# A change to a kernel

A Trainium2 kernel in raw Bass. Each change is traced through the code before it is run; then its result is given, and at the end why.

## The inputs

From the reference program:

~~~python
D_MODEL = 1024
BATCH = 1
SEQ = 512
DEPTH = 1
DEC_BATCH = 8
DEC_SEQ = 1
PAST_LEN = 512
PAGE_SIZE = 128
SSD_HEADS = 16
SSD_HEAD_DIM = 64
SSD_WIDTH = SSD_HEADS * SSD_HEAD_DIM
SSD_GROUPS = 2
SSD_STATE = 128
SSD_CONV = 4
SSD_CONV_DIM = SSD_WIDTH + 2 * SSD_GROUPS * SSD_STATE
SSD_CHUNK = 128
SC_WIDTH = 512
SC_CONV = 3
SB_HEADS = 8
SB_HEAD_DIM = 64
SB_WIDTH = SB_HEADS * SB_HEAD_DIM
SB_BLOCK = 128
SB_BIAS_INIT = -6.0
N_BRANCHES = 3
D_FF = 2816
EPS = 1e-6
IN_SPLITS = (N_BRANCHES * D_MODEL, SSD_WIDTH, SSD_CONV_DIM, SSD_HEADS,
             SC_WIDTH, SC_WIDTH, SC_WIDTH, SB_WIDTH, SB_WIDTH, SB_WIDTH)
IN_COLS = sum(IN_SPLITS)
kernel_name = "hybrid_ssd_shortconv_stickbreaking_macaron_step"
~~~

The reference program's inputs, by name, type and shape:

~~~text
x_prompt: float32 [1, 512, 1024]
x_sample: float32 [8, 1, 1024]
cache_sb_k: float32 [1, 40, 128, 8, 64]
cache_sb_v: float32 [1, 40, 128, 8, 64]
page_table: int32 [8, 4]
state_ssd: float32 [1, 8, 16, 64, 128]
state_ssd_conv: float32 [1, 8, 3, 1536]
state_sc_conv: float32 [1, 8, 2, 512]
ffn1_norm: float32 [1, 1024]
ffn1_w_gate: float32 [1, 1024, 2816]
ffn1_w_up: float32 [1, 1024, 2816]
ffn1_w_down: float32 [1, 2816, 1024]
mix_norm: float32 [1, 1024]
w_in: float32 [1, 1024, 8720]
gate_bias: float32 [1, 3072]
ssd_conv_w: float32 [1, 4, 1536]
ssd_conv_b: float32 [1, 1536]
ssd_dt_bias: float32 [1, 16]
ssd_a_log: float32 [1, 16]
ssd_d: float32 [1, 16]
ssd_norm: float32 [1, 1024]
sc_conv_w: float32 [1, 3, 512]
sb_q_norm: float32 [1, 64]
sb_k_norm: float32 [1, 64]
sb_logit_bias: float32 [1, 8]
w_proj_a: float32 [1, 1024, 1024]
w_proj_b: float32 [1, 512, 1024]
w_proj_c: float32 [1, 512, 1024]
w_out: float32 [1, 1024, 1024]
ffn2_norm: float32 [1, 1024]
ffn2_w_gate: float32 [1, 1024, 2816]
ffn2_w_up: float32 [1, 1024, 2816]
ffn2_w_down: float32 [1, 2816, 1024]
~~~

## The kernel

This version passes the check below. Parts that the changes do not touch are left out, as marked.

~~~python
from contextlib import ExitStack
import concourse.bass as bass
from concourse import mybir
F32 = mybir.dt.float32
F32R = mybir.dt.float32r
I32 = mybir.dt.int32
ALU = mybir.AluOpType
ACT = mybir.ActivationFunctionType
AX_X = mybir.AxisListType.X
ds = bass.ds
P = 128
D = 1024
NP = 512
NS = 8
T = NP + NS
HALF = T // 2
DT = D // P
D_FF = 2816
FT = D_FF // P
EPS = 1e-6
HD = 64
SB_HEADS = 8
SB_T = SB_HEADS * HD // P
PAGES = 4
SSD_HEADS = 16
SSD_T = SSD_HEADS * HD // P
GROUPS = 2
GT = SSD_T // GROUPS
CH = NP // P
XBC_T = SSD_T + 2 * GROUPS
SC_T = 4
# ... lines 32 to 51 left out
SLOTS = 4
# ... lines 53 to 55 left out
U_ATT, O_ATT = U_DT + 1, O_DT + 1
U_GATE, O_GATE = U_ATT + 8 * SB_T, O_ATT + 8 * SB_T
# ... lines 58 to 65 left out
SCORE_AT = [0, 512, 1024, 896]
SCORE_W = [512, 384, 256, 128]
# ... lines 68 to 72 left out
        self.sem, self.n = sem, n
    def now(self, i, k=0):
        return self.n * i + (self.n + k + 1)
    def before(self, i, k=0):
# ... lines 77 to 79 left out
        self.eng, self.sem, self.n, self.step = eng, sem, 0, 0
# ... lines 81 to 89 left out
def build(nc, ins, outs):
    ctx = ExitStack()
    with ctx:
        def sb(name, shape, dt=F32):
            return ctx.enter_context(nc.sbuf_tensor(name, shape, dt))
        def sem(name):
            return ctx.enter_context(nc.semaphore(name))
        ARENA = 128 * 1024
# ... lines 98 to 112 left out
        after = sb("after", [P, P])
# ... lines 114 to 125 left out
        ps = ctx.enter_context(nc.psum_tensor("ps", [P, 8, 512], F32))
        flat = ps[:, :, :].rearrange("p b c -> p (b c)")
        def plan(at, *tenants):
            made = []
            for name, shape, dt in tenants:
                size = 4
                for n in shape[1:]:
                    size *= n
                made.append(nc.alloc_sbuf_tensor_at(name, shape, dt, offset=arena_at + at))
                at += (size + 31) // 32 * 32
            assert at <= ARENA, (tenants[0][0], at, ARENA)
            return made + [at]
        x, after_x = plan(0, ("x", [P, DT, T], F32))
        hid_hi, hid_lo, _ = plan(after_x, ("hid_hi", [P, FT, T], F32R), ("hid_lo", [P, FT, T], F32R))
        m_hi, m_lo, y_hi, y_lo, _ = plan(ARENA - 4 * T * 48, ("m_hi", [P, DT, T], F32R), ("m_lo", [P, DT, T], F32R),
                                         ("y_hi", [P, 16, T], F32R), ("y_lo", [P, 16, T], F32R))
        part, _ = plan(ARENA - 4 * T * 40, ("part", [P, DT, T], F32))
        gates, end_gates = plan(after_x, ("gates", [P, GATE_SLOTS, T], F32))
        assert end_gates <= ARENA - 4 * T * 48
        zs, yc, yb, xb, qdec, dt_t, la_t, end_branch = plan(
# ... lines 146 to 148 left out
        ysq, ysum, _ = plan(4 * T * (SSD_T + SB_T + SC_T), ("ysq", [P, 2, T], F32), ("ysum", [P, GROUPS, T], F32))
        qr, kr, vr, qh, kh, v_tok, zb, lg, spl, strict, _ = plan(
            end_branch, ("qr", [P, T], F32), ("kr", [P, T], F32), ("vr", [P, T], F32), ("qh", [P, T], F32),
            ("kh", [P, T], F32), ("v_tok", [P, CH, P], F32), ("zb", [P, 2, SCORES], F32),
            ("lg", [P, 2, SCORES], F32), ("spl", [P, 2, SCORES], F32), ("strict", [P, P], F32))
        pages, q_row, qb, zd, lgd, spd, end_sample = plan(
# ... lines 155 to 161 stand in the diff
            ("dt_tok", [P, CH, SSD_HEADS], F32), ("la_tok", [P, CH, SSD_HEADS], F32),
            ("cs_tok", [P, CH, SSD_HEADS], F32), ("to_end", [P, CH, SSD_HEADS], F32),
            ("ch_dec", [P, CH, SSD_HEADS], F32), ("cs_t", [SSD_HEADS, T], F32),
            ("sprev", [P, XBC_T, 3, NS], F32), ("scprev", [P, SC_T, 2, NS], F32), ("cdec", [P, XBC_T, NS], F32),
            ("ctmp", [P, XBC_T, NS], F32), ("dtda", [P, SSD_T, 2, NS], F32), ("dtda_t", [SSD_HEADS, 2, NS], F32),
            ("xdd", [P, SSD_T, NS], F32), ("bc_row", [2 * GROUPS * NS, P], F32))
        (b_tok, cb, xd, xde, hin, gbuf, csc, state, stmp, outer, bb, cbb, ydec, scx, sctail, end_ssd) = plan(
            end_branch, ("b_tok", [P, GROUPS, CH, P], F32), ("cb", [P, GROUPS, NP], F32),
            ("xd", [P, 2, CH, P], F32), ("xde", [P, CH, P], F32),
            ("hin", [P, CH + 1, P], F32), ("gbuf", [P, 2, NP], F32), ("csc", [P, 2, NP], F32),
            ("state", [P, 2, NS, P], F32), ("stmp", [P, NS, P], F32), ("outer", [P, NS, P], F32), ("bb", [P, NS, P], F32),
            ("cbb", [P, NS, P], F32), ("ydec", [P, NS], F32), ("scx", [P, 2 + T], F32),
# ... lines 174 to 179 left out
        bc_kept = nc.dram_tensor("bc_kept", (2 * GROUPS * NS, P), F32, kind="Internal").ap()
        q_kept = nc.dram_tensor("q_kept", (SB_T * NS, P), F32, kind="Internal").ap()
        gates_kept = nc.dram_tensor("gates_kept", (P, GATES, T), F32, kind="Internal").ap()
        row_e, row_s, row_l = sq[0:SSD_HEADS, :], sumsq[0:SSD_HEADS, :], cs_t[:, :]
# ... lines 184 to 214 left out
        def signal(name, n):
            signals.append(Signal(sem(name), n))
            return signals[-1]
# ... lines 218 to 239 left out
        pages_used = signal("pages_used", SLOTS)
        kq_ready = signal("kq_ready", SLOTS)
        gate_kept = [sem("gate_kept0"), sem("gate_kept1")]
        spd_ready = sem("spd_ready")
        zd_ready = sem("zd_ready")
        lgd_ready = sem("lgd_ready")
# ... lines 246 to 251 stand in the diff
        b_turned = sem("b_turned")
        b_tok_ready = sem("b_tok_ready")
        cb_made = sem("cb_made")
        cb_ready = sem("cb_ready")
        yc_sampled = sem("yc_sampled")
        bc_turned = sem("bc_turned")
        bc_row_ready = sem("bc_row_ready")
        bc_row_kept = sem("bc_row_kept")
# ... lines 260 to 265 stand in the diff
        cdec_conved = sem("cdec_conved")
        xdd_ready = sem("xdd_ready")
        ssd_written = sem("ssd_written")
        conv_ready = signal("conv_ready", SLOTS)
        xs_ready = signal("xs_ready", SLOTS)
        xs_turned = signal("xs_turned", 2)
# ... lines 272 to 311 left out
        def round_unit(u0, step, kt):
            s, r = u0 % STAGES, u0 % SPLITS
            nc.scalar.wait_ge(w_landed[s], 16 * (u0 // STAGES + 1) + 16 // STAGES * step)
            nc.scalar.wait_ge(unit_done, u0 + 1 + step)
            nc.scalar.activation(w_hi[:, r, 0:kt, :], stage[:, s, 0:kt, :], ACT.Copy).then_inc(hi_ready, 1)
        def rest_unit(u0, step, kt):
            s, r = u0 % STAGES, u0 % SPLITS
            nc.vector.wait_ge(hi_ready, u0 + 1 + step)
            nc.vector.tensor_tensor(w_lo[:, r, 0:kt, :], stage[:, s, 0:kt, :], w_hi[:, r, 0:kt, :].bitcast(F32),
                                    ALU.subtract).then_inc(unit_split, 1)
        def multiply_unit(u0, step, o0, ostep, kt, rhs, start=True, stop=True, ready=None):
# ... lines 323 to 327 left out
            for k in range(kt):
# ... lines 329 to 331 left out
                for n, (wt, v) in enumerate(((w_hi, hi), (w_hi, lo), (w_lo, hi))):
                    for h in range(2):
                        mm = nc.tensor.matmul(out[:, h, :], wt[:, r, k, :], v[:, h * HALF:(h + 1) * HALF],
                                              start=start and k == 0 and n == 0,
                                              stop=stop and k == kt - 1 and n == 2)
            mm.then_inc(unit_done, 1)
        def evac_buffer(g):
            return (silu, prod)[g % 2]
        def take_gate(u0, o0, g, step=0):
            nc.vector.wait_ge(gate_kept[g % 2], 16 * (g // 2 + 1) + 8 * step)
            wait_unit(nc.vector, u0, step)
            nc.vector.tensor_tensor(halves(evac_buffer(g)[:, :]), acc(o0), halves(rstd[:, :]), ALU.mult
                                    ).then_inc(acc_read, 1)
        def keep_gate(o0, g, step=0):
            wait_output(nc.scalar, o0, step)
            nc.scalar.dma_start(gates_kept[:, ds(step + g, 1), :], evac_buffer(g)[:, :].unsqueeze(1)
                                ).then_inc(gate_kept[g % 2], 16)
# ... lines 349 to 370 left out
        def _(sp):
# ... lines 372 to 393 left out
            with sp.Fori(0, SB_T) as t:
                for j in range(8):
                    load_unit(U_ATT + j, 8 * t, w["w_in"][:, :, ds(t * w_in_step[j] + w_in_att[j], P)], DT)
                    if j == 5:
                        sp.wait_ge(qk_normed.sem, qk_normed.now(t, 1))
                        sp.dma_start(outs["k_t"][:, ds(t, 1), :], kh[:, :].unsqueeze(1)).then_inc(kv_written, 16)
                        sp.dma_start(outs["v_t"][:, ds(t, 1), :], vr[:, :].unsqueeze(1)).then_inc(kv_written, 16)
# ... lines 401 to 417 left out
            sp.wait_ge(yc_ready.sem, yc_ready.now(SB_T - 1))
            sp.dma_start(sprev[:, :, :, :], ins["ssd_prev"]).then_inc(conv_in, 16)
            sp.dma_start(scprev[:, :, :, :], ins["sc_prev"]).then_inc(conv_in, 16)
            sp.wait_ge(kv_written, 32 * SB_T + 32)
# ... lines 422 to 431 left out
            with sp.Fori(0, NS // SLOTS) as i:
                for b in range(SLOTS):
                    sp.wait_ge(pages_used.sem, pages_used.now(NS // SLOTS - 1, b))
                    sp.wait_ge(pvd_done.sem, pvd_done.before(i, b))
# ... lines 436 to 439 left out
            sp.wait_ge(pvd_done.sem, pvd_done.now(NS // SLOTS - 1, SLOTS - 1))
            def state_ap(dram, t):
                return dram[0, :, 2 * t:2 * t + 2].rearrange("b e p n -> (e p) b n")
            def load_state(t):
                k = t % 2
                if t >= 2:
                    sp.wait_ge(state_written[k], 16 * (t // 2))
                    sp.wait_ge(sample_done.sem, sample_done.now(0, t - 2))
                sp.dma_start(state[:, k, :, :], state_ap(ins["state_ssd"], t)).then_inc(state_landed[k], 16)
            def load_bc(g, k):
                rows = bc_kept[(GROUPS * k + g) * NS:(GROUPS * k + g + 1) * NS, :]
                sp.dma_start((bb, cbb)[k][:, :, :].rearrange("p b n -> p (b n)"),
                             rows.rearrange("b n -> (b n)").partition_broadcast(P)).then_inc(bc_landed[k], 16)
            def load_next(n):
                if n < 3 * SC_T:
                    load_sc(n)
                elif n < 3 * SC_T + G_POST:
                    load_gate(GATES - G_POST + n - 3 * SC_T, first=U_POST - (GATES - G_POST))
            sp.wait_ge(bc_row_kept, 16)
            load_bc(0, 0)
            load_bc(0, 1)
            load_state(0)
            sp.dma_start(outs["ssd_conv_p"], xb[:, :, NP:NP + 3]).then_inc(out_written, 16)
            sp.dma_start(outs["ssd_conv_s"][:, :, 2, :], xb[:, :, 3 + NP:3 + T]).then_inc(out_written, 16)
            sp.wait_ge(conv_in, 32)
            sp.dma_start(outs["ssd_conv_s"][:, :, 0:2, :], sprev[:, :, 1:3, :]).then_inc(out_written, 16)
            sp.dma_start(outs["sc_conv_s"][:, :, 0, :], scprev[:, :, 1, :]).then_inc(out_written, 16)
            for t in range(SSD_T):
# ... lines 468 to 499 left out
        def _(act):
# ... lines 501 to 509 left out
            def inverse_rms(n):
# ... lines 511 to 515 left out
                nc.scalar.activation(rstd[:, :], rstd[:, :], ACT.Exp, scale=-0.5).then_inc(rstd_ready, 1)
            def ffn_a(n, u_a, o_a):
                def turn(a, i):
                    for j in range(4):
                        m = j // 2
                        h = 2 * i + (2 * a + m)
                        u, o = u_a + 4 * a + j, o_a + 4 * a + j
                        round_unit(u + 1, 4 * i, DT)
                        if a == 0 and j == 0:
                            inverse_rms(2 * (n - 1))
                            act.preload_act_table(ACT.Silu)
                        wait_output(act, o, 4 * i)
                        if j % 2 == 0:
                            nc.scalar.activation(silu[:, :], silu[:, :], ACT.Silu).then_inc(silu_ready, 1)
                        else:
                            nc.scalar.activation(hid_hi[:, ds(h, 1), :], prod[:, :].unsqueeze(1), ACT.Copy
                                                 ).then_inc(hid_hi_ready, 1)
# ... lines 533 to 555 left out
            with act.Fori(0, SB_T) as t:
                link.loop(t, 2 + 2 * 2 * 2)
                up = 8 * t
                def rms_inverse(k, dst):
# ... lines 560 to 562 left out
                    nc.scalar.activation(dst, dst, ACT.Exp, scale=-0.5).then_inc(qk_root.sem, 1)
# ... lines 564 to 570 left out
                def weights(e):
                    act.wait_ge(tail_taken.sem, tail_taken.now(t, e))
                    nc.scalar.activation(zb[:, e, :], zb[:, e, :], ACT.Exp).then_inc(w_exped.sem, 1)
# ... lines 574 to 588 left out
                round_unit(U_ATT + 7, up, DT)
                softplus_log(1)
                round_unit(U_ATT + 8, up, DT)
                weights(1)
            link.end(SB_T)
# ... lines 594 to 618 stand in the diff
            with act.Fori(0, NS // SLOTS) as i:
                for b in range(SLOTS):
                    pass_gate(G_PRE + b, SLOTS * i)
            act.wait_ge(zd_ready, 1)
            link(nc.scalar.activation(lgd[:, :, :, :], zd[:, :, :, :], ACT.Abs))
            link(nc.scalar.activation(lgd[:, :, :, :], lgd[:, :, :, :], ACT.Exp, scale=-1.0))
# ... lines 625 to 627 left out
            nc.scalar.activation(to_end[:, :, :], to_end[:, :, :], ACT.Exp).then_inc(prep_a, 1)
            nc.scalar.activation(ch_dec[:, :, :], flat[:, 7 * 512:7 * 512 + CH * SSD_HEADS].rearrange(
                "p (c h) -> p c h", c=CH), ACT.Exp).then_inc(prep_a, 1)
            keep_gate(O_GATE + G0_PREP, G0_PREP)
            act.wait_ge(wd_raw, 1)
            nc.scalar.activation(zd[:, :, :, :], zd[:, :, :, :], ACT.Exp).then_inc(wd_ready, 1)
# ... lines 634 to 640 left out
            def decays(t, e):
                act.wait_ge(seg_ready.sem, seg_ready.now(0, 2 * t + e))
                nc.scalar.activation(csc[:, e, :], ps[:, (6, 4)[e], :], ACT.Exp).then_inc(ecs_ready.sem, 1)
                nc.scalar.activation(gbuf[:, e, :], gbuf[:, e, :], ACT.Exp).then_inc(decay_ready.sem, 1)
# ... lines 645 to 647 left out
            with act.Fori(0, NS // SLOTS) as i:
                for b in range(SLOTS):
                    pass_gate(G0_V + b, SLOTS * i)
                    act.wait_ge(conv_ready.sem, conv_ready.now(i, b))
                    nc.scalar.activation(xb[:, ds(SLOTS * i + b, 1), 0:NP], (sq, sumsq)[b % 2][:, 0:NP].unsqueeze(1),
                                         ACT.Silu).then_inc(xs_ready.sem, 1)
# ... lines 654 to 690 left out
            for c in range(DT):
# ... lines 692 to 694 left out
                if c == 0:
                    act.preload_act_table_set("natural_log_exp_and_others")
                    for g in range(GROUPS):
# ... lines 698 to 700 left out
                        nc.scalar.activation(ysum[:, g, :], ysum[:, g, :], ACT.Exp, scale=-0.5).then_inc(yroot_ready, 1)
# ... lines 702 to 715 left out
        def _(dve):
# ... lines 717 to 735 left out
                def turn(a, i):
                    for j in range(4):
                        m = j // 2
                        h = 2 * i + (2 * a + m)
                        u, o = u_a + 4 * a + j, o_a + 4 * a + j
                        rest_unit(u + 1, 4 * i, DT)
                        if a == 0 and j == 0:
                            dve.wait_ge(rstd_ready, 2 * n - 1)
                        if j % 2 == 0:
                            wait_unit(dve, u, 4 * i)
                            scaled(halves(silu[:, :]), o).then_inc(acc_read, 1)
                        else:
                            dve.wait_ge(silu_ready, h + (1 + (n - 1) * FT))
                            link(nc.vector.tensor_tensor(silu[:, :], silu[:, :], rstd[:, :], ALU.mult))
                            wait_unit(dve, u, 4 * i)
                            nc.vector.tensor_tensor(halves(prod[:, :]), acc(o), halves(silu[:, :]), ALU.mult
                                                    ).then_inc(acc_read, 1)
                            dve.wait_ge(hid_hi_ready, h + (1 + (n - 1) * FT))
                            nc.vector.tensor_tensor(hid_lo[:, ds(h, 1), :], prod[:, :].unsqueeze(1),
                                                    hid_hi[:, ds(h, 1), :].bitcast(F32), ALU.subtract
                                                    ).then_inc(hid_ready, 1)
# ... lines 757 to 791 left out
            with dve.Fori(0, SB_T) as t:
# ... lines 793 to 802 left out
                def bias_z(e):
                    dve.wait_ge(scored.sem, scored.now(t, e))
                    for part in SCORE_PARTS:
                        nc.vector.tensor_scalar(zb[:, e, part], flat[:, 2048 + part.start:2048 + part.stop],
                                                sb_bias[:, ds(2 * t + e, 1)], None, ALU.add).then_inc(z_biased.sem, 1)
# ... lines 808 to 813 left out
                def softplus(e):
                    for n, part in enumerate(SCORE_PARTS):
                        dve.wait_ge(log_ready.sem, log_ready.now(t, 2 * e + n))
                        last = nc.vector.scalar_tensor_tensor(spl[:, e, part], zb[:, e, part], 0.0, lg[:, e, part],
# ... lines 818 to 868 left out
                nc.vector.tensor_copy(yc[:, ds(t, 1), 0:NP], ps[:, 7:8, :]).then_inc(yc_ready.sem, 1)
            link.end(SB_T)
            dve.wait_ge(q_turned, 1)
            nc.vector.tensor_copy(q_row[:, :], ps[0:SB_T * NS, 4, 0:P]).then_inc(q_row_ready, 1)
            dve.wait_ge(qk_normed.sem, qk_normed.now(SB_T - 1, 1))
            def pass_gate(g, step=0, first=(U_GATE, O_GATE)):
                rest_unit(first[0] + g + 1, step, DT)
                take_gate(first[0] + g, first[1] + g, g, step)
            def conv(dst, t):
                link(nc.vector.tensor_scalar(dst, xb[:, t, 0:NP], conv_w[:, 0, t:t + 1], conv_w[:, 4, t:t + 1],
                                             ALU.mult, ALU.add))
                for k in range(1, 4):
                    last = nc.vector.scalar_tensor_tensor(dst, xb[:, t, k:k + NP], conv_w[:, k, t:t + 1], dst,
                                                          ALU.mult, ALU.add)
                    if k < 3:
                        link(last)
# ... lines 885 to 907 stand in the diff
            def tap(k):
                return conv_w[:, k, :].unsqueeze(2).broadcast_to([P, XBC_T, NS])
            link(nc.vector.tensor_tensor(cdec[:, :, :], sprev[:, :, 0, :], tap(0), ALU.mult))
            for src, k in ((sprev[:, :, 1, :], 1), (sprev[:, :, 2, :], 2), (xb[:, :, 3 + NP:3 + T], 3)):
# ... lines 912 to 918 stand in the diff
                    dve.wait_ge(kq_ready.sem, kq_ready.now(i, b))
                    nc.vector.tensor_reduce(zd[:, :, ds(SLOTS * i + b, 1), :].rearrange("p g o h -> p (g o) h"),
                                            pages[:, b, :, :].rearrange("p g (h d) -> p g h d", d=HD), AX_X, ALU.add
                                            ).then_inc(pages_used.sem, 1)
            dve.wait_ge(pages_used.sem, pages_used.now(NS // SLOTS - 1, SLOTS - 1))
            nc.vector.tensor_tensor(zd[:, :, :, :].rearrange("p g b h -> p (g b) h"),
# ... lines 925 to 939 left out
            nc.vector.tensor_tensor(to_end[:, :, :], ps[:, 7, 0:CH * R].rearrange(tok, c=CH), cs_tok[:, :, :],
                                    ALU.subtract).then_inc(prep_d, 1)
            take_gate(U_GATE + G0_PREP, O_GATE + G0_PREP, G0_PREP)
            dve.wait_ge(taild_ready, 1)
            nc.vector.tensor_tensor(zd[:, :, :, :], zd[:, :, :, :],
                                    ps[:, 6, 0:PAGES * NS * SB_HEADS].rearrange("p (g b h) -> p g b h", g=PAGES, b=NS),
                                    ALU.subtract).then_inc(wd_raw, 1)
            pass_gate(G0_PREP + 1)
            dve.wait_ge(prep_p, 3)
            nc.vector.tensor_copy(cs_t[:, 0:NP], ps[0:R, 4, :]).then_inc(prep_d, 1)
            nc.vector.tensor_copy(dtda[:, :, :, :], ps[:, 5, 0:SSD_T * 2 * NS].rearrange(
                "p (t k b) -> p t k b", t=SSD_T, k=2)).then_inc(prep_d, 1)
            dve.wait_ge(prep_a, 9)
            dve.wait_ge(prep_d, 7)
            nc.vector.tensor_tensor(xdd[:, :, :], cdec[:, 0:SSD_T, :], dtda[:, :, 0, :], ALU.mult).then_inc(xdd_ready, 1)
            dve.wait_ge(bc_turned, 1)
# ... lines 956 to 961 stand in the diff
                    conved = (sq, sumsq)[b % 2][:, 0:NP].unsqueeze(1)
                    if b < 2:
                        dve.wait_ge(xs_ready.sem, xs_ready.before(i, b + 2))
                    else:
                        dve.wait_ge(xs_ready.sem, xs_ready.now(i, b - 2))
                    link(nc.vector.tensor_scalar(conved, xb[:, t, 0:NP], conv_w[:, 0, t], conv_w[:, 4, t], ALU.mult,
                                                 ALU.add))
                    for k in range(1, 4):
                        tap_ = nc.vector.scalar_tensor_tensor(conved, xb[:, t, k:k + NP], conv_w[:, k, t], conved,
                                                              ALU.mult, ALU.add)
# ... lines 972 to 993 stand in the diff
            gates_stored(dve, GATES - G_POST)
            dve.wait_ge(zs_ready, 1)
            def tile_xd(t):
                dve.wait_ge(xs_turned.sem, xs_turned.now(0, t))
                nc.vector.tensor_tensor(xd[:, t % 2, :, :].rearrange("p c (h d) -> p c h d", h=2),
                                        ps[:, 4, :].rearrange("p (c h d) -> p c h d", c=CH, h=2),
                                        dt_tok[:, :, 2 * t:2 * t + 2].unsqueeze(3).broadcast_to([P, CH, 2, HD]),
                                        ALU.mult).then_inc(xd_ready.sem, 1)
            def tile_states(t):
# ... lines 1003 to 1005 left out
                last = nc.vector.tensor_copy(hin[:, 1, :], ps[:, 5, 0:P])
                for c in range(1, CH):
                    link(last)
                    for e in range(2):
                        cols = slice(HD * e, HD * e + HD)
                        last = nc.vector.scalar_tensor_tensor(
                            hin[:, c + 1, cols], hin[:, c, cols], ch_dec[:, c, 2 * t + e:2 * t + e + 1],
                            ps[:, 5, P * c + HD * e:P * c + HD * e + HD], ALU.mult, ALU.add)
                last.then_inc(hin_ready.sem, 1)
            def head_seg(t, e):
                h = 2 * t + e
                dve.wait_ge(cs_spread.sem, cs_spread.now(0, h))
                for c in range(CH):
                    last = nc.vector.tensor_scalar(gbuf[:, e, P * c:P * c + P], ps[:, (6, 4)[e], P * c:P * c + P],
                                                   cs_tok[:, c, h:h + 1], 0.0, ALU.subtract, ALU.min)
                last.then_inc(seg_ready.sem, 1)
# ... lines 1022 to 1025 left out
            def tile_y(t):
# ... lines 1027 to 1029 left out
                nc.vector.tensor_tensor(zs[:, t, 0:NP], zs[:, t, 0:NP], x_t, ALU.mult).then_inc(y_ready.sem, 1)
# ... lines 1031 to 1040 left out
            def sc_unit(it, j):
# ... lines 1042 to 1047 left out
                elif j == 1:
# ... lines 1049 to 1051 left out
                    nc.vector.tensor_copy(sctail[:, it, :], scx[:, NP:2 + T]).then_inc(sc_tail_copied, 1)
# ... lines 1053 to 1058 left out
                    for n in range(2):
                        link(nc.vector.scalar_tensor_tensor(prod[:, NP:T], scprev[:, it, n, :],
                                                            sc_w[:, n, it:it + 1], prod[:, NP:T], ALU.mult, ALU.add))
                    link(nc.vector.tensor_tensor(prod[:, :], prod[:, :], rstd[:, :], ALU.mult))
                else:
                    nc.vector.tensor_tensor(halves(yb[:, it, :]), acc(o), halves(prod[:, :]), ALU.mult
                                            ).then_inc(acc_read, 1)
# ... lines 1066 to 1073 stand in the diff
                if t and t % 2 == 0:
                    sc_unit(it - 1, 2)
                tile_states(t)
# ... lines 1077 to 1087 left out
            def low_y(first, src, n, tiles):
                dve.wait_ge(yhi_ready, n + 1)
                nc.vector.tensor_tensor(y_lo[:, first:first + tiles, :], src,
                                        y_hi[:, first:first + tiles, :].bitcast(F32), ALU.subtract).then_inc(y_split, 1)
# ... lines 1092 to 1099 left out
            for c in range(DT):
# ... lines 1101 to 1108 left out
                if c in (1, 3):
                    g = c // 2
                    dve.wait_ge(yroot_ready, g + 1)
                    for t in range(GT * g, GT * g + GT):
                        last = nc.vector.scalar_tensor_tensor(zs[:, t, :], zs[:, t, :], ssd_cols[:, 1, t:t + 1],
                                                              ysum[:, g, :], ALU.mult, ALU.mult)
                    last.then_inc(yprod_ready, 1)
# ... lines 1116 to 1141 left out
        def _(pool):
# ... lines 1143 to 1145 left out
            nc.gpsimd.affine_select(out=ident[:, :], in_=ident[:, :], compare_op=ALU.not_equal, fill=1.0, base=0,
                                    pattern=[[-1, P]], channel_multiplier=1).then_inc(consts_set, 1)
            nc.gpsimd.affine_select(out=upto[:, :], in_=ones[:, :], compare_op=ALU.is_ge, fill=0.0, base=0,
                                    pattern=[[1, P]], channel_multiplier=-1).then_inc(consts_set, 1)
            nc.gpsimd.affine_select(out=after[:, :], in_=ones[:, :], compare_op=ALU.is_ge, fill=0.0, base=-1,
                                    pattern=[[-1, P]], channel_multiplier=1).then_inc(consts_set, 1)
            def add_squares(n):
                for k in range(DT):
# ... lines 1154 to 1156 left out
                    else:
                        pool.wait_ge(sumsq_ready, n * DT + k)
                        nc.gpsimd.tensor_tensor(sumsq[:, :], sumsq[:, :], sq[:, :], ALU.add).then_inc(sumsq_ready, 1)
# ... lines 1160 to 1165 left out
            with pool.Fori(0, NS // SLOTS) as i:
                for b in range(SLOTS):
# ... lines 1168 to 1170 left out
                    nc.gpsimd.tensor_tensor(tiles, tiles, query.unsqueeze(1).broadcast_to([P, PAGES, SB_T, P]),
                                            ALU.mult).then_inc(kq_ready.sem, 1)
            pool.wait_ge(kq_ready.sem, kq_ready.now(NS // SLOTS - 1, SLOTS - 1))
            e2 = expand[:, :, :].rearrange("h t m -> h (t m)")
            link(nc.gpsimd.memset(e2, 1.0))
            link(nc.gpsimd.affine_select(out=e2, in_=e2, compare_op=ALU.is_ge, fill=0.0, base=0,
# ... lines 1177 to 1182 stand in the diff
                total = ysum[:, t // GT, :]
                pool.wait_ge(ysq_ready, t + 1)
                if t % GT == 0:
                    nc.gpsimd.tensor_copy(total, ysq[:, t % 2, :]).then_inc(ysum_ready, 1)
                else:
                    pool.wait_ge(ysum_ready, t)
                    nc.gpsimd.tensor_tensor(total, total, ysq[:, t % 2, :], ALU.add).then_inc(ysum_ready, 1)
            pool.wait_ge(pvd_done.sem, pvd_done.now(NS // SLOTS - 1, SLOTS - 1))
            pool.wait_ge(prep_a, 11)
# ... lines 1192 to 1234 left out
        def _(pe):
            def stats(n):
                pe.wait_ge(sumsq_ready, DT * (n + 1))
                for h in range(2):
                    mm = nc.tensor.matmul(ps[:, 4 + h, 0:HALF], ones[:, :], sumsq[:, h * HALF:(h + 1) * HALF],
                                          start=True, stop=True)
                mm.then_inc(stats_ready, 1)
# ... lines 1242 to 1260 left out
            with pe.Fori(0, SB_T) as t:
                def unit(j):
                    multiply_unit(U_ATT + j, 8 * t, O_ATT + j, 8 * t, DT, xg)
                def head_sums(k, src):
# ... lines 1265 to 1269 left out
                    for h in range(2):
                        mm = nc.tensor.matmul(ps[:, 4 + 2 * k + h, 0:HALF], blocks[:, :],
                                              src[:, h * HALF:(h + 1) * HALF], start=True, stop=True)
                    mm.then_inc(qk_summed.sem, 1)
                def scores(e):
# ... lines 1275 to 1281 left out
                    mm.then_inc(scored.sem, 1)
                def tails(e):
                    pe.wait_ge(sp_ready.sem, sp_ready.now(t, e))
                    for j in range(CH):
                        at = SCORE_AT[j]
                        mm = nc.tensor.matmul(flat[:, 2048 + at:2048 + at + SCORE_W[j]], after[:, :],
                                              spl[:, e, at:at + SCORE_W[j]], start=True, stop=j == CH - 1)
                        for later in range(j + 1, CH):
                            skip = P * (later - j)
                            mm = nc.tensor.matmul(flat[:, 2048 + at + skip:2048 + at + SCORE_W[j]], ones[:, :],
                                                  spl[:, e, SCORE_AT[later]:SCORE_AT[later] + SCORE_W[later]],
                                                  start=False, stop=later == CH - 1)
                    mm.then_inc(tail_summed.sem, 1)
                def values(e):
                    pe.wait_ge(w_ready.sem, w_ready.now(t, e))
                    pe.wait_ge(v_tok_ready.sem, v_tok_ready.now(t))
                    cols = slice(HD * e, HD * e + HD)
                    for j in range(CH):
                        mm = nc.tensor.matmul(ps[cols, 7, P * j:NP], v_tok[:, j, cols],
                                              zb[:, e, SCORE_AT[j]:SCORE_AT[j] + SCORE_W[j]],
                                              start=j == 0, stop=j == CH - 1)
                    mm.then_inc(pv_done.sem, 1)
# ... lines 1304 to 1313 left out
                for c in range(CH):
                    mm = nc.tensor.transpose(ps[:, 7, P * c:P * c + P], vr[:, P * c:P * c + P], ident[:, :])
                mm.then_inc(v_turned.sem, 1)
# ... lines 1317 to 1333 left out
            R = SSD_HEADS
            pe.wait_ge(prep_d, 3)
            for c in range(CH):
                for bank, src in ((4, dt_t), (5, la_t)):
                    mm = nc.tensor.transpose(ps[:, bank, R * c:R * c + R], src[:, P * c:P * c + P], ident[0:R, 0:R])
            mm.then_inc(prep_p, 1)
# ... lines 1340 to 1346 left out
            for g in range(PAGES):
                for later in range(g, PAGES):
                    mm = nc.tensor.matmul(ps[:, 6, W8 * g:W8 * g + W8], (after if later == g else ones)[:, :],
                                          spd[:, later, :, :].rearrange("p b h -> p (b h)"), start=later == g,
                                          stop=later == PAGES - 1)
            mm.then_inc(taild_ready, 1)
# ... lines 1353 to 1357 left out
            pe.wait_ge(prep_a, 4)
            for t in range(SSD_T):
                mm = nc.tensor.matmul(ps[:, 5, 2 * NS * t:2 * NS * t + 2 * NS], expand[:, t, :],
                                      dtda_t[:, :, :].rearrange("p k b -> p (k b)"), start=True, stop=True)
            mm.then_inc(prep_p, 1)
            pe.wait_ge(prep_d, 7)
            pe.wait_ge(prep_a, 9)
            nc.tensor.transpose(ps[0:2 * GROUPS * NS, 4, 0:P], cdec[:, SSD_T:XBC_T, :].rearrange("p t b -> p (t b)"),
                                ident[:, :]).then_inc(bc_turned, 1)
            pe.wait_ge(wd_ready, 1)
            pe.wait_ge(prep_a, 11)
            with pe.Fori(0, NS // SLOTS) as i:
# ... lines 1370 to 1391 stand in the diff
            def spread(t, e):
                pe.wait_ge(head_cs_ready.sem, head_cs_ready.now(0, 2 * t + e))
                nc.tensor.matmul(ps[:, (6, 4)[e], :], ones[0:R, :], head_cs[e], start=True, stop=True
                                 ).then_inc(cs_spread.sem, 1)
            pe.wait_ge(xs_ready.sem, xs_ready.now(NS // SLOTS - 1, SLOTS - 1))
            def turn(t):
                if t:
                    pe.wait_ge(g_ready.sem, g_ready.now(0, 2 * t - 1))
                    pe.wait_ge(csc_ready.sem, csc_ready.now(0, 2 * t - 1))
# ... lines 1401 to 1408 stand in the diff
                spread(t, 1)
                pe.wait_ge(xde_ready.sem, xde_ready.now(0, t))
                pe.wait_ge(hin_ready.sem, hin_ready.now(0, t - 1))
                for c in range(CH):
                    mm = nc.tensor.matmul(ps[:, 5, P * c:P * c + P], b_tok[:, t // GT, c, :], xde[:, c, :], start=True,
                                          stop=True)
                mm.then_inc(states_ready.sem, 1)
                for j in ((0,), (1, 2))[t % 2]:
                    multiply_unit(u + j, 0, o + j, 0, DT, xg)
                for e in range(2):
# ... lines 1419 to 1423 left out
                    rows = slice(HD * e, HD * e + HD)
                    for c in range(CH):
                        cols = slice(P * c, P * c + P)
                        nc.tensor.matmul(ps[rows, 7, cols], xd[:, t % 2, c, rows], gbuf[:, e, cols], start=True, stop=False)
# ... lines 1428 to 1435 stand in the diff
            pe.wait_ge(ysum_ready, SSD_T)
            for g in range(GROUPS):
                for h in range(2):
                    mm = nc.tensor.matmul(ps[:, 4 + 2 * g + h, 0:HALF], ones[:, :],
                                          ysum[:, g, h * HALF:(h + 1) * HALF], start=True, stop=True)
                mm.then_inc(ysum_spread, 1)
            with pe.Fori(0, DT // 2) as i:
                for c in range(2):
# ... lines 1444 to 1446 left out
                    for n in range(2):
                        pe.wait_ge(y_split, n + 1)
                        pe.wait_ge(acc_read, o + n + 1 + 4 * i)
                        for k in range(4):
                            for m, (wt, v) in enumerate(((w_hi, y_hi), (w_hi, y_lo), (w_lo, y_hi))):
                                for h in range(2):
                                    mm = nc.tensor.matmul(acc(o + n)[:, h, :], wt[:, r, 4 * n + k, :],
                                                          v[:, 8 + 4 * n + k, h * HALF:(h + 1) * HALF],
                                                          start=k == 0 and m == 0, stop=k == 3 and m == 2)
                        mm.then_inc((b_done, unit_done)[n], 1)
# ... lines 1457 to 1465 left out
def kernel(**inputs):
# ... lines 1467 to 1470 left out
    def cols(v):
# ... lines 1472 to 1514 left out
~~~

## The check

Each version is built for the chip and then run in the instruction-level simulator with its race detector on. The run must end, and the outputs must be finite and agree with the reference within bounds. A version can fail by a data race, a semaphore race, a deadlock, NaN or inf, wrong values, a read of memory that it has not written, or a refusal by the build. The simulator fills memory that was never written with NaN and refuses most reads of bytes that still belong to an earlier tile. The race detector takes semaphore waits and drains, with what follows from them, as order. Queue order serves between TensorE's matmuls and transposes, except in the row-tile case below; on another engine it does not order a compute instruction's write after an earlier compute instruction's read, whatever the distance. It also counts as data races, when nothing orders them, two engines on one PSUM bank and 32-partition quadrant, reads included; two matmuls from different row tiles of one tiling mode into one bank and quadrant; and two Pool instructions in which different Q7 cores both read or both write the same 16 partitions, the cores being counted from each operand's start partition. A wait on an engine's compute instruction covers its earlier compute instructions. Most reads of SBUF or PSUM bytes last written under another tensor's name are refused, padding included.

## Change 1, to the kernel above

~~~diff
--- before.py
+++ after.py
@@ -155,7 +155,11 @@
             end_branch, ("pages", [P, SLOTS, PAGES, 512], F32), ("q_row", [SB_T * NS, P], F32),
             ("qb", [P, SB_T, NS, P], F32), ("zd", [P, PAGES, NS, SB_HEADS], F32),
             ("lgd", [P, PAGES, NS, SB_HEADS], F32), ("spd", [P, PAGES, NS, SB_HEADS], F32))
-        expand, _ = plan(end_sample - 4 * 3 * 256 - 4 * NS * 512, ("expand", [SSD_HEADS, SSD_T, P], F32))
+        expand, own, own_v, token_rows, wd4, at_ = plan(
+            end_sample - 4 * 3 * 256 - 4 * NS * 512, ("expand", [SSD_HEADS, SSD_T, P], F32),
+            ("own", [P, SB_HEADS, HD], F32), ("own_v", [P, NS // SLOTS, SB_HEADS * HD], F32),
+            ("token_rows", [P, SLOTS], F32), ("wd4", [P, PAGES, SLOTS * SB_HEADS], F32))
+        assert at_ <= end_sample - 4 * 3 * 256
         (bt, ct, dt_tok, la_tok, cs_tok, to_end, ch_dec, cs_t, sprev, scprev, cdec, ctmp, dtda, dtda_t, xdd, bc_row,
          _) = plan(
             end_sample, ("bt", [P, GROUPS, NP], F32), ("ct", [P, GROUPS, NP], F32),
@@ -246,6 +250,10 @@
         taild_ready = sem("taild_ready")
         wd_raw = sem("wd_raw")
         wd_ready = sem("wd_ready")
+        wd4_ready = signal("wd4_ready", 1)
+        own_set = sem("own_set")
+        own_v_ready = sem("own_v_ready")
+        v_summed = sem("v_summed")
         pvd_done = signal("pvd_done", SLOTS)
         expand_set = sem("expand_set")
         bc_conved = sem("bc_conved")
@@ -260,6 +268,8 @@
         bc_landed = [sem("b_landed"), sem("c_landed")]
         prep_d = sem("prep_d")
         prep_a = sem("prep_a")
+        s_used = sem("s_used")
+        inverse_ready = sem("inverse_ready")
         prep_p = sem("prep_p")
         conv_in = sem("conv_in")
         zs_ready = sem("zs_ready")
@@ -594,25 +604,36 @@
             def pass_gate(g, step=0, first=(U_GATE, O_GATE)):
                 round_unit(first[0] + g + 1, step, DT)
                 keep_gate(first[1] + g, g, step)
+            def round_gate(g):
+                round_unit(U_GATE + g, 0, DT)
+            round_gate(1)
             act.wait_ge(prep_d, 1)
             link(nc.scalar.activation(row_e, dt_t[:, :], ACT.Abs))
             nc.scalar.activation(row_e, row_e, ACT.Exp, scale=-1.0).then_inc(prep_a, 1)
             nc.scalar.activation(ssd_rows[:, 1:2], ssd_rows[:, 1:2], ACT.Exp).then_inc(prep_a, 1)
-            pass_gate(0)
             act.wait_ge(prep_d, 2)
             nc.scalar.activation(row_l, row_s, ACT.Ln).then_inc(prep_a, 1)
+            act.wait_ge(prep_a, 3)
+            act.wait_ge(s_used, 1)
+            nc.scalar.activation(row_s, row_l, ACT.Exp, scale=-1.0).then_inc(inverse_ready, 1)
+            round_gate(2)
+            keep_gate(O_GATE, 0)
             act.wait_ge(prep_d, 3)
             nc.scalar.activation(dtda_t[:, 1, :], la_t[:, NP:T], ACT.Exp).then_inc(prep_a, 1)
-            pass_gate(1)
+            round_gate(3)
+            keep_gate(O_GATE + 1, 1)
+            act.preload_act_table(ACT.Silu)
             for g in range(2):
                 for k in range(GROUPS):
                     part = (bt, ct)[g][:, k, :]
                     act.wait_ge(bc_conved, GROUPS * g + k + 1)
                     nc.scalar.activation(part, part, ACT.Silu).then_inc(prep_a, 1)
-                if g == 1:
-                    act.wait_ge(cdec_conved, 1)
-                    nc.scalar.activation(cdec[:, :, :], cdec[:, :, :], ACT.Silu).then_inc(prep_a, 1)
-                pass_gate(2 + g)
+                if g == 0:
+                    round_gate(4)
+                    keep_gate(O_GATE + 2, 2)
+            act.wait_ge(cdec_conved, 1)
+            nc.scalar.activation(cdec[:, :, :], cdec[:, :, :], ACT.Silu).then_inc(prep_a, 1)
+            keep_gate(O_GATE + 3, 3)
             nc.scalar.activation(zs[:, :, :], zs[:, :, :], ACT.Silu).then_inc(zs_ready, 1)
             assert G_PRE == 4 and G_PREP == 2
             act.preload_act_table_set("natural_log_exp_and_others")
@@ -885,23 +906,27 @@
                 return last
             R = SSD_HEADS
             nc.vector.tensor_scalar(dt_t[:, :], dt_t[:, :], ssd_rows[:, 0:1], None, ALU.add).then_inc(prep_d, 1)
-            pass_gate(0)
+            rest_unit(U_GATE + 1, 0, DT)
             dve.wait_ge(prep_a, 1)
             nc.vector.tensor_scalar(row_s, row_e, 1.0, None, ALU.add).then_inc(prep_d, 1)
             dve.wait_ge(prep_d, 2)
-            link(nc.vector.scalar_tensor_tensor(la_t[:, :], row_s, -1.0, row_e, ALU.add, ALU.subtract))
-            dve.wait_ge(prep_a, 3)
-            link(nc.vector.reciprocal(row_s, row_s))
+            nc.vector.scalar_tensor_tensor(la_t[:, :], row_s, -1.0, row_e, ALU.add, ALU.subtract).then_inc(s_used, 1)
+            take_gate(U_GATE, O_GATE, 0)
+            rest_unit(U_GATE + 2, 0, DT)
+            dve.wait_ge(inverse_ready, 1)
+            dve.wait_ge(s_used, 1)
             link(nc.vector.tensor_tensor(la_t[:, :], la_t[:, :], row_s, ALU.mult))
             link(nc.vector.tensor_tensor(row_l, row_l, la_t[:, :], ALU.subtract))
             link(nc.vector.scalar_tensor_tensor(dt_t[:, :], dt_t[:, :], 0.0, row_l, ALU.max, ALU.add))
             nc.vector.tensor_copy(dtda_t[:, 0, :], dt_t[:, NP:T])
             nc.vector.tensor_scalar(la_t[:, :], dt_t[:, :], ssd_rows[:, 1:2], -1.0, ALU.mult, ALU.mult
                                     ).then_inc(prep_d, 1)
-            pass_gate(1)
+            take_gate(U_GATE + 1, O_GATE + 1, 1)
+            rest_unit(U_GATE + 3, 0, DT)
             for k in range(GROUPS):
                 conv(bt[:, k, :], SSD_T + k).then_inc(bc_conved, 1)
-            pass_gate(2)
+            take_gate(U_GATE + 2, O_GATE + 2, 2)
+            rest_unit(U_GATE + 4, 0, DT)
             for k in range(GROUPS):
                 conv(ct[:, k, :], SSD_T + GROUPS + k).then_inc(bc_conved, 1)
             dve.wait_ge(conv_in, 32)
@@ -912,7 +937,7 @@
                 link(nc.vector.tensor_tensor(ctmp[:, :, :], src, tap(k), ALU.mult))
                 link(nc.vector.tensor_tensor(cdec[:, :, :], cdec[:, :, :], ctmp[:, :, :], ALU.add))
             nc.vector.tensor_tensor(cdec[:, :, :], cdec[:, :, :], tap(4), ALU.add).then_inc(cdec_conved, 1)
-            pass_gate(3)
+            take_gate(U_GATE + 3, O_GATE + 3, 3)
             with dve.Fori(0, NS // SLOTS) as i:
                 for b in range(SLOTS):
                     pass_gate(G_PRE + b, SLOTS * i)
@@ -956,6 +981,9 @@
             nc.vector.tensor_copy(bc_row[:, :], ps[0:2 * GROUPS * NS, 4, 0:P]).then_inc(bc_row_ready, 1)
             with dve.Fori(0, NS // SLOTS) as i:
                 link.loop(i, 3 * SLOTS)
+                dve.wait_ge(wd_ready, 1)
+                nc.vector.tensor_copy(wd4[:, :, :].rearrange("p g (b h) -> p g b h", b=SLOTS),
+                                      zd[:, :, ds(SLOTS * i, SLOTS), :]).then_inc(wd4_ready.sem, 1)
                 for b in range(SLOTS):
                     pass_gate(G0_V + b, SLOTS * i)
                     t = ds(SLOTS * i + b, 1)
@@ -972,22 +1000,28 @@
                         if k < 3:
                             link(tap_)
                     tap_.then_inc(conv_ready.sem, 1)
+                dve.wait_ge(own_set, 1)
+                dve.wait_ge(pvd_done.sem, pvd_done.now(i, SLOTS - 1))
+                nc.vector.tensor_tensor(own_v[:, ds(i, 1), :], ps[:, 7:8, :],
+                                        own[:, :, :].rearrange("p h d -> p (h d)").unsqueeze(1), ALU.mult
+                                        ).then_inc(own_v_ready, 1)
+                dve.wait_ge(own_v_ready, i + 1)
             link.end(NS // SLOTS)
             dve.wait_ge(pvd_done.sem, pvd_done.now(NS // SLOTS - 1, SLOTS - 1))
             nc.vector.memset(hin[:, 0, :], 0.0)
             nc.vector.memset(scx[:, 0:2], 0.0)
-            pvd = ps[:, 7, 0:NS * SB_HEADS].rearrange("p (b t e) -> p e t b", b=NS, t=SB_T)
-            for e in range(2):
-                rows = slice(HD * e, HD * e + HD)
-                nc.vector.tensor_copy(yc[rows, :, NP:T], pvd[rows, e]).then_inc(yc_sampled, 1)
             for g in range(GROUPS):
                 dve.wait_ge(b_turned, g + 1)
                 nc.vector.tensor_copy(b_tok[:, g, :, :], ps[:, 4 + g, :].rearrange("p (c n) -> p c n", c=CH)
                                       ).then_inc(b_tok_ready, 1)
+            dve.wait_ge(v_summed, 1)
+            nc.vector.tensor_copy(yc[:, :, NP:T].rearrange("p t (i b) -> p t i b", i=NS // SLOTS),
+                                  ps[:, 6, 0:SB_T * NS].rearrange("p (i t b) -> p t i b", i=NS // SLOTS, t=SB_T)
+                                  ).then_inc(yc_sampled, 1)
             for g in range(GROUPS):
                 dve.wait_ge(cb_made, g + 1)
                 chunks = "p (c l) -> p c l"
-                nc.vector.tensor_tensor(cb[:, g, :].rearrange(chunks, c=CH), ps[:, 6 + g, :].rearrange(chunks, c=CH),
+                nc.vector.tensor_tensor(cb[:, g, :].rearrange(chunks, c=CH), ps[:, 7 - g, :].rearrange(chunks, c=CH),
                                         upto[:, :].unsqueeze(1).broadcast_to([P, CH, P]), ALU.mult
                                         ).then_inc(cb_ready, 1)
             dve.wait_ge(cb_ready, GROUPS)
@@ -1066,8 +1100,8 @@
             for t in range(SSD_T):
                 it = t // 2
                 u = U_SSD + 3 * it
+                tile_xd(t)
                 head_seg(t, 0)
-                tile_xd(t)
                 head_seg(t, 1)
                 if t:
                     tile_y(t - 1)
@@ -1177,6 +1211,14 @@
                                          pattern=[[1, SSD_T * P]], channel_multiplier=-HD))
             nc.gpsimd.affine_select(out=e2, in_=e2, compare_op=ALU.is_ge, fill=0.0, base=HD - 1,
                                     pattern=[[-1, SSD_T * P]], channel_multiplier=HD).then_inc(expand_set, 1)
+            link(nc.gpsimd.memset(own[:, :, :], 0.0))
+            link(nc.gpsimd.memset(token_rows[:, :], 0.0))
+            for b in range(SLOTS):
+                rows = slice(32 * b, 32 * b + 32)
+                nc.gpsimd.affine_select(out=own[rows, :, :], in_=own[rows, :, :], compare_op=ALU.not_equal, fill=1.0,
+                                        base=-SB_HEADS * b, pattern=[[-1, SB_HEADS], [0, HD]], channel_multiplier=1)
+                last = nc.gpsimd.memset(token_rows[rows, b:b + 1], 1.0)
+            last.then_inc(own_set, 1)
             pool.wait_ge(bc_row_ready, 1)
             pool.dma_start(bc_kept, bc_row[:, :]).then_inc(bc_row_kept, 16)
             def add_y(t):
@@ -1370,22 +1412,28 @@
                 for b in range(SLOTS):
                     gate(G0_V + b, SLOTS * i)
                     pe.wait_ge(page_landed[b], 64 * i + 64 * (NS // SLOTS + 1))
-                    for t in range(SB_T):
-                        for g in range(PAGES):
-                            mm = nc.tensor.matmul(ps[:, 7, ds(i * (2 * SB_T * SLOTS) + 2 * (SB_T * b + t), 2)],
-                                                  pages[:, b, g, P * t:P * t + P],
-                                                  zd[:, g, ds(SLOTS * i + b, 1), 2 * t:2 * t + 2].rearrange(
-                                                      "p o h -> p (o h)"), start=g == 0, stop=g == PAGES - 1)
+                    pe.wait_ge(wd4_ready.sem, wd4_ready.now(i))
+                    rows = slice(4 * SB_HEADS * b, 4 * SB_HEADS * (b + 1))
+                    for g in range(PAGES):
+                        mm = nc.tensor.matmul(ps[rows, 7, :], wd4[:, g, :],
+                                              pages[:, b, g, :], start=g == 0, stop=g == PAGES - 1)
                     mm.then_inc(pvd_done.sem, 1)
             for g in range(GROUPS):
                 for c in range(CH):
                     mm = nc.tensor.transpose(ps[:, 4 + g, P * c:P * c + P], bt[:, g, P * c:P * c + P], ident[:, :])
                 mm.then_inc(b_turned, 1)
-            pe.wait_ge(yc_sampled, 2)
+            pe.wait_ge(own_v_ready, NS // SLOTS)
+            for i in range(NS // SLOTS):
+                for t in range(SB_T):
+                    mm = nc.tensor.matmul(ps[:, 6, SLOTS * (SB_T * i + t):SLOTS * (SB_T * i + t + 1)],
+                                          own_v[:, i, P * t:P * t + P], token_rows[:, :], start=True, stop=True)
+            mm.then_inc(v_summed, 1)
             for g in range(GROUPS):
+                if g:
+                    pe.wait_ge(yc_sampled, 1)
                 for c in range(CH):
                     cols = slice(P * c, P * c + P)
-                    mm = nc.tensor.matmul(ps[:, 6 + g, cols], bt[:, g, cols], ct[:, g, cols], start=True, stop=True)
+                    mm = nc.tensor.matmul(ps[:, 7 - g, cols], bt[:, g, cols], ct[:, g, cols], start=True, stop=True)
                 mm.then_inc(cb_made, 1)
             pe.wait_ge(b_tok_ready, GROUPS)
             pe.wait_ge(cb_ready, GROUPS)
@@ -1401,8 +1449,8 @@
                 for c in range(CH):
                     mm = nc.tensor.transpose(ps[:, 4, P * c:P * c + P], x_tile(t)[:, P * c:P * c + P], ident[:, :])
                 mm.then_inc(xs_turned.sem, 1)
+            turn(0)
             spread(0, 0)
-            turn(0)
             for t in range(SSD_T):
                 u, o = U_SSD + 3 * (t // 2), O_SSD + 3 * (t // 2)
                 pe.wait_ge(xd_ready.sem, xd_ready.now(0, t))
@@ -1428,8 +1476,8 @@
                         mm = nc.tensor.matmul(ps[rows, 7, cols], hin[:, c, rows], csc[:, e, cols], start=False,
                                               stop=True)
                     if e == 0 and t < SSD_T - 1:
+                        turn(t + 1)
                         spread(t + 1, 0)
-                        turn(t + 1)
                 mm.then_inc(y_summed.sem, 1)
             for g in range(GATES - G_POST, GATES):
                 gate(g, first=(U_POST - (GATES - G_POST), O_POST - (GATES - G_POST)))
~~~

### Trace

1. The diff, in order.
   - Plan: `expand` is joined, over the bytes of `qb`, by `own`, `own_v`, `token_rows` and `wd4`.
   - Semaphores: `wd4_ready`, `own_set`, `own_v_ready`, `v_summed`, `s_used` and `inverse_ready` are added.
   - ACT: gate rounding is reordered, and `row_s` becomes exp(-ln s) in place of a DVE reciprocal.
   - DVE: the matching reorder, then a `wd4` copy and an `own_v` product from bank 7 in the sampling loop. `yc` is now sampled from bank 6, and `cb` reads bank `7 - g`.
   - DVE tail: `tile_xd(t)` moves before `head_seg(t, 0)`.
   - Pool: `own` and `token_rows` are built, then `own_set`.
   - PE: the value product goes to bank 7 in four quadrants, then come a token sum into bank 6, `cb` in banks 7 and 6, and `turn` before `spread`.
   - The SP stream has no hunk.

2. Softplus. Does ACT overwrite `row_s` while DVE still reads it? `la_t` is made from `row_s` with `.then_inc(s_used, 1)`, and ACT waits `s_used, 1` and `prep_a, 3` before the Exp. DVE then waits `inverse_ready, 1` before its multiply, and `s_used, 1` covers its own `la_t` write. `prep_a` still counts 1, 2, 3 (Ln), 4 (`dtda_t`), 8 (four Silu), 9 (`cdec`), 11 (`to_end`, `ch_dec`), so the waits at 4, 9 and 11 keep their meaning.

3. Gate order. Can ACT and DVE block each other? ACT runs round 1, prep, round 2, keep 0, round 3, keep 1, round 4, keep 2, keep 3. DVE runs rest 1, prep, take 0, rest 2, take 1, rest 3, `bt` convs, take 2, rest 4, `ct` convs, take 3. Each rest n follows a round n that does not depend on it; take 2 needs keep 0, already issued. ACT's Silu on `bt` needs convs that follow rest 3, and round 3 comes earlier. No cycle appears.

4. Pool constants. For b = 1, `own[32:64]` gets 1.0 where -8 + x - h = 0, so row 32 + 8 + h, which is the row holding token b, head h in `wd4`'s `(b h)` order, the channel being counted from the operand's start. The full-width memsets are both under `link`, so the row-sliced instructions, whose cores differ for b ≥ 1, come after them. The row slices start alike within one b and are disjoint between b. `own_set` sits on the last memset and covers the earlier selects.

5. Sampling loop, bank 7. The matmul has K = 128, M = 32, N = 512 fp32: one whole bank, at start partition 0, 32, 64 or 96. The Trainium skill's tensor-engine page allows column tiles at those four starts, and its PSUM page clears bits per bank and quadrant, so `start=g == 0` for one b leaves the others alone.
   - i = 0: DVE copies `wd4` after `wd_ready`; PE waits `wd4_ready.now(0)`, does b = 0..3, and `pvd_done.now(0, 3)` releases the `own_v` product.
   - i = 1: DVE has waited `own_v_ready, 1` before copying `wd4` again, so PE's `wd4_ready.now(1)` orders its new bank 7 writes behind DVE's read. The overwrite of `wd4` is behind `pvd_done.now(0, 3)`.
   - The loop holds 12 links, as `link.loop(i, 3 * SLOTS)` says.

6. Token sum and `cb`. PE waits `own_v_ready, 2`, writes bank 6 columns 0 to 31, and increments `v_summed`. DVE reads `(i t b)` into `yc`. `cb` for g = 0 uses bank 7, already read; g = 1 uses bank 6 after `yc_sampled, 1`. DVE's two `b_tok` copies need only `b_turned`, which PE gives first. This closes.

7. Tail order. PE turns tile t into bank 4, spreads e = 0 into bank 6, waits `xd_ready`, then spreads e = 1 into bank 4. DVE runs `tile_xd` and then the segments, the same order, so nothing waits in a circle.

8. Bytes of the new tensors, from `end_branch`. `pages` is 4·4·512·4 = 32768 and `q_row` 512, so `qb` starts at 33280 and ends at 49664. The offset `end_sample - 3072 - 16384` is also 33280. Then:
   - `expand` 33280–37376
   - `own` 37376–39424
   - `own_v` 39424–43520 (i = 1 from 41472)
   - `token_rows` 43520–43536, padded to 43552
   - `wd4` 43552–44064

   The assert holds with 5600 bytes spare. `qb` was last read by Pool, which waits the last `kq_ready` before building constants; DVE waited on `kq_ready` too. Who else owns these bytes afterwards?

9. The SSD plan starts at `end_branch` too: `b_tok` to 4096, `cb` 8192, `xd` 12288, `xde` 14336, `hin` 16896, `gbuf` 20992, `csc` 25088, `state` 33280, `stmp` 37376, `outer` 41472, `bb` 45568, `cbb` 49664. So `bb` [41472, 45568) covers the second half of `own_v`, all of `token_rows` and all of `wd4`.

10. Who writes `bb`, and behind what? SP `load_bc(0, 0)` issues the broadcast DMA into `bb`. The printed SP lines before it run without a gap: `sp.wait_ge(pvd_done.sem, pvd_done.now(NS // SLOTS - 1, SLOTS - 1))`, three definitions and `load_next`, `sp.wait_ge(bc_row_kept, 16)`, `load_bc(0, 0)`. `bc_row_kept` comes from Pool's DMA of `bc_row`, which DVE made before the sampling loop. Neither wait depends on the last `own_v` product or on `v_summed`.

11. Does `pvd_done` suffice? It covers PE's last read of `wd4`. But DVE's i = 1 product into `own_v[:, 1, :]` starts only after that same `pvd_done.now(1, 3)`, and PE reads `own_v` and `token_rows` later still, after eight transposes and `own_v_ready, 2`. From that one increment, SP's DMA into [41472, 45568) and DVE's write into [41472, 43520) run in parallel, as do the DMA and PE's reads of 39424–43536. No semaphore joins them. The DMA writes all 128 partitions, so every row overlaps.

12. Others in the overlay. `state` ends at 33280, below the new tensors, and `cbb` starts at 45568, above them. DVE's `hin` and `scx` memsets fall outside 33280–44064. The conflict with `bb` is therefore the one the diff brings in here.

13. Weighing. The arithmetic, gate order, banks and Pool cores close. The unordered `bb` DMA against `own_v` and `token_rows` holds on every schedule, because the missing order is structural. If the DMA landed first, PE would also read bytes now under `bb`'s name; but the write by DVE and the write by the DMA already conflict, and the detector would report that ahead of any value comparison. The forecast is a data race in SBUF.

Verdict before the run: it fails with a data race (chance of passing: 4 in 100).

### Result

The version failed with a data race.

~~~text
RaceCondition: Single-core race (core 0)
WRITE(own_v_85) without proper synchronization with prior op WRITE(bb_114) that updates b_landed to 16, but this WRITE only waited on b_landed >= 0. The prior op is SDMA packets on HWDGE queue of SP (qSPDynamicHW) engines 0,1,2,3,4,5,6,7,8,9,10,11,12,13,14,15 (#211 on engine 0).
Prior Instruction I-1207 :  SP DMACopy wait:S[bc_row_kept]>=16 out=[dt.float32@bb_114_set:[[1024, 128], [1, 1024]]] in=[dt.float32@bc_kept_set:[[0, 128], [1, 1024]]] queue=qSPDynamicHW mode=Copy oob_is_err=True cce_op=AluOpType.bypass single_packet=False ant_dge_precooked=True  update:S[b_landed]+=16
Current Instruction I-3721 : DVE TensorTensor out=[dt.float32@own_v_85_set:R[DVE_tmp_3726][[1024, 128], [1, 512]]] in=[dt.float32@ps_set+3584:[[4096, 128], [1, 512]], dt.float32@own_84_set:[[512, 128], [1, 512]]] op=AluOpType.mult  update:S[own_v_ready]++1
~~~

## Trying a fix

Steps 8 to 11 found this: `own_v` at 39424–43520 runs into `bb` at 41472–45568. I-1207, the SP broadcast updating `b_landed`, and I-3721, the DVE product, both follow `pvd_done` only. The repair keeps `own_v` and `token_rows` off `bb`, and holds back Pool, the likely writer of `outer`, until `v_summed`.

~~~diff
--- before.py
+++ after.py
@@ -156,8 +156,9 @@
             ("qb", [P, SB_T, NS, P], F32), ("zd", [P, PAGES, NS, SB_HEADS], F32),
             ("lgd", [P, PAGES, NS, SB_HEADS], F32), ("spd", [P, PAGES, NS, SB_HEADS], F32))
-        expand, own, own_v, token_rows, wd4, at_ = plan(
-            end_sample - 4 * 3 * 256 - 4 * NS * 512, ("expand", [SSD_HEADS, SSD_T, P], F32),
+        own, own_v, token_rows, expand, wd4, at_ = plan(
+            end_sample - 4 * 3 * 256 - 4 * NS * 512,
             ("own", [P, SB_HEADS, HD], F32), ("own_v", [P, NS // SLOTS, SB_HEADS * HD], F32),
-            ("token_rows", [P, SLOTS], F32), ("wd4", [P, PAGES, SLOTS * SB_HEADS], F32))
+            ("token_rows", [P, SLOTS], F32), ("expand", [SSD_HEADS, SSD_T, P], F32),
+            ("wd4", [P, PAGES, SLOTS * SB_HEADS], F32))
         assert at_ <= end_sample - 4 * 3 * 256
         (bt, ct, dt_tok, la_tok, cs_tok, to_end, ch_dec, cs_t, sprev, scprev, cdec, ctmp, dtda, dtda_t, xdd, bc_row,
@@ -1231,4 +1232,5 @@
                     nc.gpsimd.tensor_tensor(total, total, ysq[:, t % 2, :], ALU.add).then_inc(ysum_ready, 1)
             pool.wait_ge(pvd_done.sem, pvd_done.now(NS // SLOTS - 1, SLOTS - 1))
+            pool.wait_ge(v_summed, 1)
             pool.wait_ge(prep_a, 11)
             pool.wait_ge(prep_d, 7)
~~~

`own` and `own_v` end at 39424 and `token_rows` at 39456, below `bb`. `expand` takes 39456–43552, and PE finishes with it before the sampling loop; `wd4` stays put behind `pvd_done`. Pool waits for the last token sum, which needs no later Pool work, and SP's weight loads gain no wait. The space total is unchanged. The risk is a left-out early writer of `stmp` or `outer` on another engine, or a fault that this race hid. Chance of passing: 77 in 100.

The patched version passed the check.

The run confirms that the layout plus the Pool wait removes the race in the simulator; it was not run on a chip. The patch cures the fault: `own_v` and `token_rows` no longer share bytes with `bb`. The end of `expand` (41472 to 43552) and `wd4` still do, and the last `pvd_done` covers PE's reads of both. Not "`pvd_done` only": SP also waits `bc_row_kept` and DVE `own_set`. Pool as writer of `outer` was a guess at left-out lines; its wait is untested alone.

## Why change 1 failed

The deciding rule is the checker's: two accesses to the same bytes by a DMA and an engine, at least one of them a write, race unless semaphore waits or drains order them. In the kernel before the change, the bytes under `bb` held `qb` there, and SP's waits on `pages_used` follow Pool's `qb` reads.

The Trainium skill's overview page calls unsynchronised concurrent access to one memory a real hazard, so a chip could get wrong `bb` or `own_v` data (not run).

The trace in hindsight. The forecast was right, by the right cause. Steps 9 to 11 decided it, and they hold. Recounted for the failing version: `bb` 41472 to 45568, `own_v` 39424 to 43520, 5600 bytes spare under the assert, 12 links per trip, 32 columns in bank 6. Step 12 did not look at `stmp`, [33280, 37376), which covers `expand`, or at `outer`, [37376, 41472), which covers `own` and the first half of `own_v`; their writers are not printed, so its conclusion that `bb` is the one conflict is unsupported. The patched version's pass shows no race there with Pool's wait in place; it does not show whether the failing version had a second one. Step 8's account of who last read `qb` rests partly on left-out Pool lines. The pass also bears out the order that steps 2 to 7 traced, in the simulator.

To carry over. When a change puts new tensors into bytes that a later plan reuses, compute both plans' byte ranges and check that each write of the later plan to the shared bytes, by DMA or by an engine, is ordered after the last write and read of the new tensors there, since an older wait may cover only the former tenant.
